# Two-layer adaptive-norm trunk: attention, gating, convolution mixing, product-key expert retrieval

A Trainium2 kernel in Tile, and a series of changes to it. Each change is traced through the code, then its result is given.

Each of two layers runs `mixing`, `retrieval` and `experts` over 256 tokens, with most activations held as regions of one SBUF tile, `arena`. Most weights arrive in the order of `Src.seq` through five `raw` slots. "whole" chunks are multiplied as fp32, and the "mat" chunks are split by `cast_step` into `hi` (ScalarE) and `lo` (VectorE), with three slots each, and queued in `ready` for `next_chunk`. `bridge` joins two stages: it updates `X`, multiplies two whole chunks while the RMS sum is formed, and hands back `outputs` and `second_pair`, which finish the first four chunks. Tile orders accesses by tile dependencies and slot releases, and the stretches under `tc.manual_schedule()` keep the written order.

## The inputs

The reference program's inputs, by name, type and shape:

~~~text
x: float32 [1, 256, 1024]
c: float32 [1, 1024]
rel_bias: float32 [32, 8]
w_ada: float32 [2, 1024, 6144]
b_ada: float32 [2, 6144]
norm1_g: float32 [2, 1024]
norm2_g: float32 [2, 1024]
w_in: float32 [2, 1024, 2048]
q_norm_g: float32 [2, 64]
k_norm_g: float32 [2, 64]
attn_sink: float32 [2, 8]
conv_w: float32 [2, 3, 256]
sgu_w: float32 [2, 4, 128, 128]
sgu_b: float32 [2, 4, 128]
out_norm_g: float32 [2, 1024]
w_out: float32 [2, 1024, 1024]
peer_wq: float32 [2, 1024, 2048]
peer_sub_keys: float32 [2, 8, 2, 128, 128]
peer_down: float32 [2, 16384, 1024]
peer_up: float32 [2, 16384, 1024]
~~~

## The kernel

This version passes the check below. Parts that the changes do not touch are left out, as marked.

~~~python
from collections import deque
from contextlib import ExitStack
import concourse.bass as bass
import concourse.tile as tile
from concourse import mybir
from concourse._compat import with_exitstack
from concourse.masks import make_identity
F32 = mybir.dt.float32
F32R = mybir.dt.float32r
F16 = mybir.dt.float16
U32 = mybir.dt.uint32
AF = mybir.ActivationFunctionType
OP = mybir.AluOpType
AX = mybir.AxisListType
P = 128
DEPTH = 2
S = 256
DC = 8
D = 1024
EPS = 1e-6
GATE_SCALE = 2.0 ** 14
NEG_FILL = -3.4028234663852886e38
V_ADA, V_N1, V_N2, V_OG, V_SINK, V_CONV, V_QG, V_KG, NVEC = 0, 48, 56, 64, 72, 80, 86, 87, 88
SH1, SC1, G1, SH2, SC2, G2 = (8 * i for i in range(6))
NP = 64
RAW = 5
AHEAD = 300
GROUPS = ("q0", "q1", "kv", "sv", "cc", "ch", "cb", "su")
IN_ORDER = ("q0", "q1", "kv", "sv", "cc", "ch", "cb", "su")
WHOLE_IN = (tuple(range(16)), (0, 1))
WHOLE_PQ = (0, 1)
WHOLE_OUT = ((), ())
OUT_ORDER = ((4, 5, 6, 7, 0, 1, 2, 3), (4, 5, 0, 1, 2, 3, 6, 7))
PLAN0 = ((6, "qk_sums v_tok"), (7, "k_norm exp"), (8, "lg00 lg01"), (9, "sm00 lg10"), (10, "sm01 lg11 sm10"), (11, "pt00 sm11 sqrt"), (12, "pt01 inv0 pt10"), (13, "pv0 ao0 sg pt11 inv1 cz"), (14, "as0 pv1 ao1 cy gs4"), (16, "an0 mix gn4 as1 gs6"), (17, "gn6"), (18, "an1"))
PLAN1 = ((6, "qk_sums v_tok"), (7, "k_norm exp"), (8, "lg00 lg01"), (9, "sm00 lg10"), (10, "sm01 lg11 sm10"), (11, "pt00 sm11 sqrt"), (12, "pt01 inv0 pt10"), (13, "pv0 ao0 sg pt11 inv1 cz"), (14, "as0 pv1 ao1 cy gs4"), (16, "an0 mix gn4 as1 gs6"), (17, "gn6"), (18, "an1"))
G_LAST = 124
FILL = 1.25
EARLY = (112, 116, 96, 100)
ADA_TAIL = 3
DVE_SQ = ()
W4_AT = 5
W4_LO = 5
SUMS_AT = 7
NG = S // 4
@with_exitstack
def hybrid_trunk(ctx: ExitStack, tc: tile.TileContext, x_in, c_in, vec_in, w_ada, w_in, w_out, w_pq,
                 keys, down, up, rel_bias, sgu_w, sgu_b, out):
    nc = tc.nc
    consts = ctx.enter_context(tc.tile_pool(name="consts", bufs=1))
    stream = ctx.enter_context(tc.tile_pool(name="stream", bufs=1))
    work = ctx.enter_context(tc.tile_pool(name="work", bufs=1))
    psum = ctx.enter_context(tc.tile_pool(name="psum", bufs=1, space=bass.MemoryType.PSUM))
    dram = ctx.enter_context(tc.tile_pool(name="dram", bufs=1, space=bass.MemoryType.DRAM))
    ident = consts.tile([P, P], F32, name="ident")
    make_identity(nc, ident)
    ones = consts.tile([P, P], F32, name="ones")
    nc.vector.memset(ones, 1.0)
    bdiag = consts.tile([P, P], F32, name="bdiag")
    nc.vector.memset(bdiag, 0.0)
    nc.vector.memset(bdiag[0:64, 0:64], 1.0)
    nc.vector.memset(bdiag[64:128, 64:128], 1.0)
    centre = consts.tile([P, P], F32, name="centre")
    nc.vector.scalar_tensor_tensor(centre, bdiag, -1.0 / 64, ident, op0=OP.mult, op1=OP.add)
    eps = consts.tile([P, 1], F32, name="eps")
    nc.vector.memset(eps, EPS)
    spare = consts.tile([P, 1], F32, name="spare")
    iota = consts.tile([P, P], F16, name="iota")
    nc.gpsimd.iota(iota, pattern=[[1, P]], base=0, channel_multiplier=0,
                   allow_small_or_imprecise_dtypes=True)
    iota4 = consts.tile([P, P, 4], F16, name="iota4")
    nc.gpsimd.iota(iota4, pattern=[[1, P], [0, 4]], base=0, channel_multiplier=0,
                   allow_small_or_imprecise_dtypes=True)
    iota16 = consts.tile([P, 16, 16], F16, name="iota16")
    nc.gpsimd.iota(iota16, pattern=[[1, 16], [0, 16]], base=0, channel_multiplier=0,
                   allow_small_or_imprecise_dtypes=True)
    vec = consts.tile([P, DEPTH, NVEC], F32, name="vec")
    nc.scalar.dma_start(vec, vec_in)
    arena = consts.tile([P, 128, S], F32, name="arena")
    flat = arena.rearrange("p a b -> p (a b)")
    hh = consts.tile([P, 2, DC, S], F32R, name="hh")
    picks = consts.tile([P, S], F32, name="picks")
    parts = consts.tile([P, 3, S], F16, name="parts")
    c_dram = dram.tile([1, D], F32, name="c_dram")
    x_dram = dram.tile([P, DC * S], F32, name="x_dram")
    def region(at, *shape):
        n = 1
        for s in shape:
            n *= s
        v = flat[:, at:at + n]
        if len(shape) == 2:
            v = v.rearrange("p (a b) -> p a b", b=shape[1])
        elif len(shape) == 3:
            v = v.rearrange("p (a b c) -> p a b c", b=shape[1], c=shape[2])
        return v
    X = region(56 * S, DC, S)
    R_P = region(0, 16, S)
    R_KN = region(16 * S, 1, S)
    R_SQ = region(17 * S, 5, S)
    R_HF = region(104 * S, DC, S)
    R_U = region(104 * S, DC, S + 1)
    R_M = region(112 * S, DC, S)
    R_RX = region(100 * S, 4, P)
    R_RB = region(96 * S, 2, 512)
    R_VT = region(23 * S, 2, P)
    R_Z = region(24 * S, 2, S + 2)
    R_CV = region(27 * S, 2, S)
    R_Y = region(29 * S, DC, S)
    R_YS = region(37 * S, DC, S)
    R_BIAS = region(45 * S, 8, S)
    R_SW = region(53 * S, 4, P)
    R_SB = region(55 * S, 2, P)
    R_L0 = region(64 * S, 8, P)
    R_L1 = region(68 * S, 8, S)
    R_PT = region(76 * S, 6, 4 * P)
    R_VN = region(88 * S, 2, 256)
    R_MX = region(92 * S, 2, S)
    R_H = region(37 * S, DC, S)
    R_QT = region(64 * S, 16, S)
    R_S = region(80 * S, 2, 16, P)
    R_KEYS = region(96 * S, 16, P)
    R_CAND = region(96 * S, 8, 80)
    R_OH = region(104 * S, 4, S).rearrange("p a b -> p (a b)").bitcast(F16).rearrange(
        "p (h i k) -> p h i k", h=8, i=16)
    R_TE = region(80 * S, 16, S).rearrange("p a b -> p (a b)").bitcast(F16).rearrange(
        "p (b h j i k) -> p b h j i k", b=2, h=8, j=2, i=16)
    R_TS = region(112 * S, 2, 8 * 32)
    R_TI = region(114 * S, 2, 8 * 32)
    R_SCR = region(116 * S, 2, 256)
    R_PK = region(118 * S, 10, P)
# ... lines 130 to 132 left out
    cact = region(123 * S, 4, S).rearrange("p a b -> p (a b)")
    nc.sync.dma_start(cact, bass.AP(tensor=c_in.tensor, offset=c_in.offset, ap=[[0, P], [1, D]]))
    nc.sync.dma_start(X, x_in)
    nc.scalar.activation(cact, cact, AF.Silu)
# ... lines 137 to 143 left out
    def dma_ahead(upto):
        while Src.loaded < min(upto, len(Src.seq)):
            kind, src, raw = Src.seq[Src.loaded]
            if kind != "early":
                raw = stream.tile([P, D], F32, name="raw", tag="raw", bufs=RAW)
            nc.sync.dma_start(raw, src)
            raws[Src.loaded] = raw
            Src.loaded += 1
    fill = deque()
    def run_fill(budget):
        Src.credit = min(budget, Src.credit + budget)
        while fill and Src.credit > 0:
            cost, fn = fill.popleft()
            fn()
            Src.credit -= cost
    def drain_fill():
        while fill:
            fill.popleft()[1]()
    def ada_chunk(layer, col, raw):
        nc.vector.scalar_tensor_tensor(raw, raw, 1.0, Src.c, op0=OP.mult, op1=OP.mult,
                                       accum_out=mods[layer][:, col:col + 1])
        n = 8
        if layer == 0 and col < G1:
            n = 1
        if (col + 1) % n == 0:
# ... lines 169 to 174 left out
    def cast_step(late=None):
        k = Src.cast
        if k >= len(Src.seq):
            return False
        dma_ahead(k + 1)
        kind, _, arg = Src.seq[k]
        raw = raws.pop(k)
        Src.cast += 1
        if kind == "ada":
            ada_chunk(arg[0], arg[1], raw)
        elif kind in ("whole", "early"):
            ready.append((raw, None))
        else:
            hi = stream.tile([P, D], F32R, name="hi", tag="hi", bufs=3)
            lo = stream.tile([P, D], F32R, name="lo", tag="lo", bufs=3)
            def low():
                if arg is None:
                    nc.vector.tensor_sub(lo, raw, hi.bitcast(F32))
                else:
                    nc.vector.scalar_tensor_tensor(lo, raw, arg, hi.bitcast(F32), op0=OP.mult,
                                                   op1=OP.subtract)
            with tc.high_priority(offset=AHEAD):
                if arg is None:
                    nc.scalar.copy(hi, raw)
                else:
                    nc.scalar.activation(hi, raw, AF.Copy, scale=arg)
                if late is None:
                    low()
                else:
                    late.append(low)
            ready.append((hi, lo))
        dma_ahead(k + RAW)
        return True
    def run_late(late):
        while late:
            late.pop(0)()
    def next_chunk(ahead=2, late=None):
        while len(ready) < 1 + ahead and cast_step(late):
            pass
        return ready.popleft()
    mods = [consts.tile([P, 48], F32, name=f"mod{i}") for i in range(DEPTH)]
    def ada(layer, groups):
        return [("ada", w_ada[layer, p], (layer, p)) for g in groups for p in range(8 * g, 8 * g + 8)]
    def mix(a, b, first=0, last=None):
        last = len(a) if last is None else last
        o, used = list(a[:first]), 0
        for n, t in enumerate(a[first:]):
            o.append(t)
            want = min(len(b), len(b) * (n + 1) // max(1, last - first))
            o += b[used:want]
            used = want
        return o + b[used:]
    def mats(src, layer, n, kind="mat"):
        return [(kind, src[layer, p], None) for p in range(n)]
    seq = []
    for layer in range(DEPTH):
        body = [("whole" if n in WHOLE_IN[layer] else "mat", w_in[layer, n], None) for n in range(16)]
        tail = [("whole" if k in WHOLE_OUT[layer] else "mat", w_out[layer, k], vec[:, layer, V_OG + k:V_OG + k + 1])
                for k in OUT_ORDER[layer]]
        if layer == 0:
# ... lines 235 to 241 left out
            body = first[:2] + body[:n] + first[2:] + mix(body[n:] + tail[:ADA_TAIL], ada(0, [2, 3, 4])) + tail[ADA_TAIL:]
        else:
            body += tail
        seq += body + [("whole" if n in WHOLE_PQ else "mat", w_pq[layer, n], None) for n in range(16)]
        dn = mats(down, layer, 128)
        seq += dn
        ups = mats(up, layer, 128)
        if layer + 1 < DEPTH:
            ups = mix(ups, ada(0, [5]) + ada(layer + 1, range(6)), 6, 120)
        seq += ups
    Src.seq = seq
    dma_ahead(RAW)
    def products(dst, w, cols, k, start, stop, **kw):
        hi, lo = w
        if lo is None:
            nc.tensor.matmul(dst, hi[:, cols], k[0], start=start, stop=stop, **kw)
            return
        nc.tensor.matmul(dst, hi[:, cols], k[0], start=start, stop=False, **kw)
        nc.tensor.matmul(dst, lo[:, cols], k[0], start=False, stop=False, **kw)
        nc.tensor.matmul(dst, hi[:, cols], k[1], start=False, stop=stop, **kw)
    def part(w, whole, d):
        return (whole[:, d, :],) if w[1] is None else (hh[:, 0, d, :S], hh[:, 1, d, :S])
    def chunk_mm(dst, w):
        for d in range(DC):
            products(dst, w, slice(d * P, (d + 1) * P), part(w, R_HF, d), d == 0, d == DC - 1)
    def bank(tag, bufs):
        return psum.tile([P, 512], F32, name=tag, tag=tag, bufs=bufs)
    def rstd(dst, ss, n):
        nc.scalar.activation(dst, ss, AF.Sqrt, scale=1.0 / n, bias=eps)
        nc.vector.reciprocal(dst, dst)
    def spread(r):
        ps = bank("g", 2)
        for b in range(2):
            nc.tensor.matmul(ps[:, b * P:(b + 1) * P], r[:, b:b + 1].to_broadcast([P, P]), ident,
                             start=True, stop=True)
        return ps
    def preload(func, after):
        nc.scalar.activation(spare, after, func, scale=0.0, bias=eps)
    def updates(acc, mod, g):
        return [lambda d=d: nc.vector.scalar_tensor_tensor(
            X[:, d, :], acc[d // 2][:, (d % 2) * S:(d % 2 + 1) * S], mod[:, g + d:g + d + 1], X[:, d, :],
            op0=OP.mult, op1=OP.add) for d in range(DC)]
    def sums(ss, d, last):
        for b in range(2):
            nc.tensor.matmul(ss[:, b:b + 1], R_YS[:, d, b * P:(b + 1) * P], ones[:, 0:1],
                             start=(d == 0 and b == 0), stop=last, skip_group_check=True)
    def inv_rms(ss):
        r = work.tile([P, 2], F32, name="rn", tag="rn", bufs=2)
        rstd(r, ss[:, :2], D)
        return spread(r)[:, :S]
    def scaled(dst, mod, sc, sh, rs, d):
        nc.vector.scalar_tensor_tensor(R_H[:, d, :], X[:, d, :], mod[:, sc + d:sc + d + 1], rs,
                                       op0=OP.mult, op1=OP.mult)
        nc.scalar.activation(dst, R_H[:, d, :], AF.Identity, bias=mod[:, sh + d:sh + d + 1])
    def first_norm():
        ss = bank("g", 2)
        for d in range(DC):
            nc.scalar.activation(R_YS[:, d, :], X[:, d, :], AF.Square)
            sums(ss, d, d == DC - 1)
        rs = inv_rms(ss)
        cast_step()
        cast_step()
        scaled(R_HF[:, 0, :], mods[0], SC1, SH1, rs, 0)
        return [lambda d=d: (cast_step(), cast_step(), scaled(R_HF[:, d, :], mods[0], SC1, SH1, rs, d)) if d else None
                for d in range(DC)]
    def bridge(layer, sc, sh, update, late):
        mod = mods[layer]
        w = [next_chunk(ahead=0)[0] for _ in range(2)]
        ps = [bank("ch", 2) for _ in range(2)]
        ss = bank("g", 2)
        nc.scalar.copy(R_U[:, :, S], mod[:, sh:sh + DC])
        def square(d):
            if d in DVE_SQ:
                nc.vector.tensor_mul(R_YS[:, d, :], X[:, d, :], X[:, d, :])
            else:
                nc.scalar.activation(R_YS[:, d, :], X[:, d, :], AF.Square)
        def multiply(d):
            for j in range(2):
                nc.tensor.matmul(ps[j][:, :S + 1], w[j][:, d * P:(d + 1) * P], R_U[:, d, :], start=(d == 0),
                                 stop=(d == DC - 1))
        for d in range(DC):
            update[d]()
        run_late(late)
        for d in range(DC):
            nc.scalar.activation(R_U[:, d, :S], X[:, d, :], AF.Copy, scale=mod[:, sc + d:sc + d + 1])
            if d:
                square(d - 1)
            if d == W4_AT:
                cast_step(late)
        square(DC - 1)
        for d in range(2, DC):
            if d == W4_LO:
                run_late(late)
            nc.vector.tensor_add(R_YS[:, d % 2, :], R_YS[:, d % 2, :], R_YS[:, d, :])
        for d in range(SUMS_AT):
            multiply(d)
        sums(ss, 0, False)
        sums(ss, 1, True)
        r = work.tile([P, 2], F32, name="rn", tag="rn", bufs=2)
        rstd(r, ss[:, :2], D)
        for d in range(SUMS_AT, DC):
            multiply(d)
        rs = spread(r)[:, :S]
        shift = work.tile([P, 2], F32, name="shift", tag="shift", bufs=2)
        y = R_M[:, 1:3, :]
        def outputs():
            nc.scalar.copy(R_M[:, 3, :], rs)
            for j in range(2):
                nc.scalar.copy(shift[:, j:j + 1], ps[j][:, S:S + 1])
                nc.vector.tensor_mul(y[:, j, :], ps[j][:, :S], R_M[:, 3, :])
            return y, shift
        def make(d):
            scaled(hh[:, 0, d, :S], mod, sc, sh, rs, d)
        def low(d):
            nc.vector.scalar_tensor_tensor(hh[:, 1, d, :S], R_H[:, d, :], mod[:, sh + d:sh + d + 1],
                                           hh[:, 0, d, :S].bitcast(F32), op0=OP.add, op1=OP.subtract)
        def second_pair(dst):
            w = [next_chunk(ahead=0), next_chunk(ahead=0)]
            make(0)
            for d in range(DC):
                if d + 1 < DC:
                    make(d + 1)
                low(d)
                for j in range(2):
                    products(dst[:, j * S:(j + 1) * S], w[j], slice(d * P, (d + 1) * P), part(w[j], None, d),
                             d == 0 and j == 0, d == DC - 1, skip_group_check=True)
        return outputs, second_pair
    def first_chunks(ps, steps):
        n = 2 * len(ps)
        w = [next_chunk(ahead=0) for _ in range(n)]
        for d in range(DC):
            steps[d]()
            for j in range(n):
                products(ps[j // 2][:, (j % 2) * S:(j % 2 + 1) * S], w[j], slice(d * P, (d + 1) * P),
                         part(w[j], R_HF, d), d == 0 and j % 2 == 0, d == DC - 1, skip_group_check=True)
    def tables(layer, after=None):
        if after is not None:
            for r in (R_BIAS, R_SW, R_SB):
                nc.scalar.copy(r[:, 0, 0:1], after)
        nc.gpsimd.dma_start(R_BIAS, rel_bias)
        nc.gpsimd.dma_start(R_SW, sgu_w[layer])
        nc.gpsimd.dma_start(R_SB, sgu_b[layer])
        nc.gpsimd.affine_select(R_SW, R_SW, pattern=[[0, 4], [1, P]], compare_op=OP.is_ge, fill=0.0,
                                base=0, channel_multiplier=-1)
        nc.gpsimd.memset(R_Z[:, :, 0:2], 0.0)
        qg = work.tile([P, 1], F32, name="qg", tag="qg", bufs=1)
        nc.vector.tensor_scalar(qg, vec[:, layer, V_QG:V_QG + 1], 0.125, None, op0=OP.mult)
        return qg
    def other_form(layer):
        if layer == 0 and len(WHOLE_IN[0]) < 16:
            for d in range(0, DC, 2):
                nc.scalar.copy(hh[:, 0, d:d + 2, :S], R_HF[:, d:d + 2, :])
                nc.vector.tensor_sub(hh[:, 1, d:d + 2, :S], R_HF[:, d:d + 2, :], hh[:, 0, d:d + 2, :S].bitcast(F32))
    def mixing(layer, qg, update=None, late=None):
        mod = mods[layer]
        def first_q(y, shift):
            b = work.tile([P, 2], F32, name="sq", tag="sq", bufs=1)
            nc.vector.tensor_scalar(b, shift, qg, None, op0=OP.mult)
            for j in range(2):
                nc.scalar.activation(R_P[:, j, :], y[:, j, :], AF.Identity, scale=qg, bias=b[:, j:j + 1])
                nc.scalar.activation(R_SQ[:, j, :], y[:, j, :], AF.Square, bias=shift[:, j:j + 1])
        def evac(n, ps):
            pair = GROUPS.index(IN_ORDER[n])
            if pair < 2:
                nc.scalar.activation(R_P[:, 2 * pair:2 * pair + 2, :].rearrange("p a b -> p (a b)"), ps,
                                     AF.Copy, scale=qg)
                nc.scalar.activation(R_SQ[:, 2 * pair:2 * pair + 2, :].rearrange("p a b -> p (a b)"), ps,
                                     AF.Square)
            else:
                nc.scalar.activation(R_P[:, 2 * pair:2 * pair + 2, :].rearrange("p a b -> p (a b)"), ps,
                                     AF.Copy)
                if pair == 2:
                    nc.scalar.activation(R_SQ[:, 4, :], ps[:, :S], AF.Square)
        rq = work.tile([P, 20], F32, name="rq", tag="rq", bufs=1)
        def qk_sums():
            ss = bank("g", 2)
            for b in range(2):
                for c in range(5):
                    at = (b * 4 + c) * 2 if c < 4 else 16 + 2 * b
                    nc.tensor.matmul(ss[:, at:at + 2], R_SQ[:, c, b * P:(b + 1) * P], bdiag[:, 0:128:64],
                                     start=True, stop=True)
            rstd(rq, ss[:, :20], 64)
        def k_norm():
            x = R_RX[:, 0:2, :]
            nc.scalar.copy(x.rearrange("p b (k i) -> p (b k) i", k=2),
                           rq[:, 16:20][:, :, None].to_broadcast([P, 4, 64]))
            ps = bank("g", 2)
            for b in range(2):
                nc.tensor.matmul(ps[:, b * P:(b + 1) * P], x[:, b, :], ident, start=True, stop=True)
            nc.vector.scalar_tensor_tensor(R_KN[:, 0, :], R_P[:, 4, :], vec[:, layer, V_KG:V_KG + 1],
                                           ps[:, :S], op0=OP.mult, op1=OP.mult)
        def v_tok():
            ps = bank("g", 2)
            for b in range(2):
                nc.tensor.transpose(ps[:, b * P:(b + 1) * P], R_P[:, 5, b * P:(b + 1) * P], ident)
            nc.scalar.copy(R_VT.rearrange("p a b -> p (a b)"), ps[:, :2 * P])
        ls = (R_L0, R_L1)
        ms = [work.tile([P, 4, 8], F32, name=f"m{b}", tag=f"m{b}", bufs=1) for b in range(2)]
        sink = vec[:, layer, V_SINK:V_SINK + 8]
        def logits(b, kv):
            w = P if b == 0 else S
            per = 512 // w
            rows = slice(64 * kv, 64 * kv + 64)
            for c0 in range(0, 4, per):
                ps = bank("acc", 4)
                for c in range(c0, c0 + per):
                    nc.tensor.matmul(ps[:, (c - c0) * w:(c - c0 + 1) * w],
                                     R_P[rows, c, b * P:(b + 1) * P], R_KN[rows, 0, :w],
                                     start=True, stop=True)
# ... lines 451 to 467 left out
        def p_trans(b, kv):
            for sb in range(b + 1):
                ps = bank("acc", 4)
                for c in range(4):
                    nc.tensor.transpose(ps[:, c * P:(c + 1) * P], ls[b][:, 4 * kv + c, sb * P:(sb + 1) * P],
                                        ident)
                at = kv if b == 0 else 2 + 2 * sb + kv
                nc.scalar.copy(R_PT[:, at, :], ps)
        pvs = {}
        def pv(b, kv):
            if kv == 0:
                pvs[b] = bank("acc", 4)
            rows = slice(64 * kv, 64 * kv + 64)
            for sb in range(b + 1):
                at = kv if b == 0 else 2 + 2 * sb + kv
                nc.tensor.matmul(pvs[b][rows, :], R_VT[:, sb, rows], R_PT[:, at, :], start=(sb == 0),
                                 stop=(sb == b))
        def inv_sum(b):
            nc.scalar.copy(R_RX.rearrange("p c (k i) -> p c k i", k=2),
                           ms[b][:, 3, :].rearrange("p (k c) -> p c k", k=2)[:, :, :, None]
                           .to_broadcast([P, 4, 2, 64]))
            ps = bank("g", 2)
            for c in range(4):
                nc.tensor.matmul(ps[:, c * P:(c + 1) * P], R_RX[:, c, :], ident, start=True, stop=True)
            nc.scalar.copy(R_RB[:, b, :], ps)
        def attn_out(b):
            t = slice(b * P, (b + 1) * P)
            y = R_Y[:, 0:4, t]
            nc.vector.tensor_mul(y, pvs[b].rearrange("p (c t) -> p c t", c=4),
                                 R_RB[:, b, :].rearrange("p (c t) -> p c t", c=4))
            nc.scalar.activation(R_YS[:, 0:4, t], y, AF.Square)
        def attn_sums(b):
            t = slice(b * P, (b + 1) * P)
            ps = bank("g", 2)
            for c in range(4):
                nc.tensor.matmul(ps[:, 0:1], R_YS[:, c, t], ones[:, 0:1], start=(c == 0), stop=(c == 3))
            r = work.tile([P, 1], F32, name="ra", tag="ra", bufs=2)
            rstd(r, ps[:, 0:1], 512)
            return r
        def whole_norm(chunks, t, r):
            for c in chunks:
                nc.vector.scalar_tensor_tensor(R_M[:, c, t], R_Y[:, c, t], vec[:, layer, V_OG + c:V_OG + c + 1],
                                               r, op0=OP.mult, op1=OP.mult)
# ... lines 511 to 524 left out
        def sgu_norm():
# ... lines 526 to 531 left out
            st = work.tile([P, 8], F32, name="st", tag="st", bufs=1)
# ... lines 533 to 552 left out
        def conv_z():
            nc.vector.tensor_mul(R_Z[:, :, 2:], R_P[:, 8:10, :], R_P[:, 10:12, :])
            for c in range(2):
                wv = lambda j: vec[:, layer, V_CONV + 3 * c + j:V_CONV + 3 * c + j + 1]
                nc.vector.tensor_scalar(R_CV[:, c, :], R_Z[:, c, 0:S], wv(0), None, op0=OP.mult)
                for j in (1, 2):
                    nc.vector.scalar_tensor_tensor(R_CV[:, c, :], R_Z[:, c, j:j + S], wv(j), R_CV[:, c, :],
                                                   op0=OP.mult, op1=OP.add)
        def conv_y():
            nc.vector.tensor_mul(R_Y[:, 4:6, :], R_CV, R_P[:, 12:14, :])
        def group_sums(a):
            nc.scalar.activation(R_YS[:, a:a + 2, :], R_Y[:, a:a + 2, :], AF.Square)
            ps = bank("g", 2)
            for b in range(2):
                for c in range(a, a + 2):
                    nc.tensor.matmul(ps[:, b:b + 1], R_YS[:, c, b * P:(b + 1) * P], ones[:, 0:1],
                                     start=(c == a), stop=(c == a + 1))
            r = work.tile([P, 2], F32, name="rg", tag="rg", bufs=2)
            rstd(r, ps[:, :2], 256)
            return r
        def group_norm(a, r):
            ps = spread(r)[:, :S]
            if a in WHOLE_OUT[layer]:
                whole_norm(range(a, a + 2), slice(0, S), ps)
                return
            cs = slice(a, a + 2)
            nc.vector.tensor_mul(R_YS[:, cs, :], R_Y[:, cs, :], ps[:, None, :].to_broadcast([P, 2, S]))
            nc.scalar.copy(hh[:, 0, cs, :S], R_YS[:, cs, :])
            nc.vector.tensor_sub(hh[:, 1, cs, :S], R_YS[:, cs, :], hh[:, 0, cs, :S].bitcast(F32))
        bufs = {}
        def chunk(n):
            if n % 2 == 0:
                bufs[n // 2] = bank("ch", 2)
            chunk_mm(bufs[n // 2][:, (n % 2) * S:(n % 2 + 1) * S], next_chunk())
        got = {}
        def keep(name, fn, *args):
            return lambda: got.__setitem__(name, fn(*args))
# ... lines 590 to 607 left out
        def run_tasks(at):
            for name in plan.get(at, ()):
                tasks[name]()
# ... lines 611 to 632 left out
        run_tasks(16)
        acc = [bank("acc", 4) for _ in range(4)]
        late = []
        for n, k in enumerate(OUT_ORDER[layer]):
            if n == 4:
                nc.gpsimd.dma_start(R_KEYS, keys[layer])
            if n < 7:
                w = next_chunk()
            else:
                manual.enter_context(tc.manual_schedule())
                w = next_chunk()
                cast_step()
                cast_step(late)
            for d in range(DC):
                products(acc[d // 2][:, (d % 2) * S:(d % 2 + 1) * S], w, slice(d * P, (d + 1) * P),
                         part(w, R_M, k), n == 0 and d % 2 == 0, n == 7, skip_group_check=True)
            if n < 7:
                run_tasks(17 + n)
        return updates(acc, mod, G1), late
    def retrieval(layer, update, late):
        def top_keys(b, hp):
            s = R_S[:, b, hp, :]
            v = R_TS[:, b, hp * 16:(hp + 1) * 16]
            ix = R_TI[:, b, hp * 16:(hp + 1) * 16].bitcast(U32)
            scr = R_SCR[:, hp % 2, :P]
            nc.vector.max(out=v[:, :8], in_=s)
            nc.vector.max_index(out=ix[:, :8], in_max=v[:, :8], in_values=s)
            nc.vector.match_replace(out=scr, in_to_replace=v[:, :8], in_values=s, imm_value=NEG_FILL)
            nc.vector.max(out=v[:, 8:], in_=scr)
            nc.vector.max_index(out=ix[:, 8:], in_max=v[:, 8:], in_values=scr)
# ... lines 663 to 668 left out
        def expand(b, h):
            t = R_TI[:, b, h * 32:(h + 1) * 32].bitcast(U32).rearrange("p (j i) -> p j i", j=2)
            nc.gpsimd.tensor_copy(R_TE[:, b, h], t[:, :, :, None].to_broadcast([P, 2, 16, 16]))
        def cand(b):
            ts = R_TS[:, b].rearrange("p (h j k) -> p h j k", h=8, j=2)
            nc.vector.tensor_tensor(R_CAND[:, :, 0:16], ts[:, :, 0, 0:1].to_broadcast([P, 8, 16]),
                                    ts[:, :, 1, :], op=OP.add)
            nc.vector.tensor_tensor(R_CAND[:, :, 16:72].rearrange("p h (i k) -> p h i k", i=7),
                                    ts[:, :, 0, 1:8][:, :, :, None].to_broadcast([P, 8, 7, 8]),
                                    ts[:, :, 1, 0:8][:, :, None, :].to_broadcast([P, 8, 7, 8]), op=OP.add)
            nc.vector.tensor_tensor(R_CAND[:, :, 72:80], ts[:, :, 0, 8:16],
                                    ts[:, :, 1, 0:1].to_broadcast([P, 8, 8]), op=OP.add)
        def top_cand(h):
            s = R_CAND[:, h, :]
            v = best[:, h * 16:(h + 1) * 16]
            ix = pos[:, h * 16:(h + 1) * 16].bitcast(U32)
            scr = R_SCR[:, h % 2, :80]
            nc.vector.max(out=v[:, :8], in_=s)
            nc.vector.max_index(out=ix[:, :8], in_max=v[:, :8], in_values=s)
            nc.vector.match_replace(out=scr, in_to_replace=v[:, :8], in_values=s, imm_value=NEG_FILL)
            nc.vector.max(out=v[:, 8:], in_=scr)
            nc.vector.max_index(out=ix[:, 8:], in_max=v[:, 8:], in_values=scr)
# ... lines 691 to 704 left out
        def match(j):
            r = rank[:, j].rearrange("p (h k) -> p h k", h=8)
            nc.vector.tensor_tensor(R_OH, r[:, :, None, :].to_broadcast([P, 8, 16, 16]),
                                    iota16[:, None, :, :].to_broadcast([P, 8, 16, 16]), op=OP.is_equal)
        def times(b, j):
            nc.vector.tensor_tensor(R_OH, R_OH, R_TE[:, b, :, j], op=OP.mult)
        def total(j):
            for n in (8, 4, 2):
                nc.vector.tensor_add(R_OH[:, :, :n], R_OH[:, :, :n], R_OH[:, :, n:2 * n])
            nc.vector.tensor_add(sel[:, j, :].rearrange("p (h k) -> p h k", h=8), R_OH[:, :, 0], R_OH[:, :, 1])
        def gate():
            bv = best.rearrange("p (h k) -> p h k", h=8)
            g = sel[:, 2, :].rearrange("p (h k) -> p h k", h=8)
            nc.vector.tensor_sub(g, bv, bv[:, :, 0:1].to_broadcast([P, 8, 16]))
            nc.scalar.activation(sel[:, 2, :], sel[:, 2, :], AF.Exp)
            nc.vector.tensor_reduce(red[:, :8], g, op=OP.add, axis=AX.X)
            nc.vector.reciprocal(red[:, :8], red[:, :8])
            nc.vector.tensor_mul(g, g, red[:, :8][:, :, None].to_broadcast([P, 8, 16]))
        def to_picks(b):
            ps = bank("g", 2)
            for j in range(3):
                nc.tensor.transpose(ps[:, j * P:(j + 1) * P], sel[:, j, :], ident)
            t = slice(b * P, (b + 1) * P)
            nc.vector.tensor_copy(picks[:, t], ps[:, 0:P])
            nc.scalar.copy(parts[:, 0, t], ps[:, P:2 * P])
            g = ps[:, 2 * P:3 * P]
            nc.scalar.activation(parts[:, 1, t], g, AF.Copy, scale=GATE_SCALE)
            nc.vector.scalar_tensor_tensor(parts[:, 2, t], g, GATE_SCALE, parts[:, 1, t],
                                           op0=OP.mult, op1=OP.subtract)
        def scores(pair):
            ps = bank("g", 2)
            for b in range(2):
                for j in range(2):
                    hp = 2 * pair + j
                    at = (2 * b + j) * P
                    nc.tensor.matmul(ps[:, at:at + P], R_QT[:, hp, b * P:(b + 1) * P],
                                     R_KEYS[:, hp, :], start=True, stop=True)
            nc.scalar.copy(R_S[:, :, 2 * pair:2 * pair + 2, :].rearrange("p b h n -> p b (h n)"),
                           ps.rearrange("p (b n) -> p b n", b=2))
            for j in range(2):
                for b in range(2):
                    hp = 2 * pair + j
                    fill.append((1.0, lambda b=b, hp=hp: top_keys(b, hp)))
        outputs, second_pair = bridge(layer, SC2, SH2, update, late)
        ps = bank("acc", 4)
        second_pair(ps)
        y, shift = outputs()
        for i in range(2):
            nc.scalar.activation(R_QT[:, i, :], y[:, i, :], AF.Identity, bias=shift[:, i:i + 1])
        nc.gpsimd.dma_start(x_dram, X.rearrange("p a b -> p (a b)"))
        preload(AF.Gelu, R_H[:, DC - 1, 0:1])
        manual.close()
        for pair in range(1, 8):
            if pair > 1:
                ps = bank("ch", 2)
                for j in range(2):
                    chunk_mm(ps[:, j * S:(j + 1) * S], next_chunk())
                    run_fill(FILL)
            nc.scalar.copy(R_QT[:, 2 * pair:2 * pair + 2, :].rearrange("p a b -> p (a b)"), ps)
            scores(pair - 1)
        def rest():
            scores(7)
            for b in range(2):
                for h in range(8):
                    fill.append((0.0, lambda b=b, h=h: expand(b, h)))
            for b in range(2):
                fill.append((0.7, lambda b=b: cand(b)))
                for h in range(8):
                    fill.append((0.8, lambda h=h: top_cand(h)))
                fill.append((1.6, ranks))
                for j in range(2):
                    fill.append((1.2, lambda j=j: match(j)))
                    fill.append((1.2, lambda b=b, j=j: times(b, j)))
                    fill.append((1.3, lambda j=j: total(j)))
                fill.append((1.0, gate))
                fill.append((0.5, lambda b=b: to_picks(b)))
        return rest
    def experts(layer, rest):
        onehots = {}
        def make_onehots(g):
            oh = work.tile([P, 4, P, 4], F16, name="oh", tag="oh", bufs=2)
# ... lines 786 to 794 left out
        def gate_mm(g):
            oh = onehots.pop(g)
            ps = bank("g", 2)
            for i in range(4):
                dst = ps[:, i * P:(i + 1) * P]
                nc.tensor.matmul(dst, oh[:, 0, :, i], oh[:, 2, :, i], start=True, stop=False)
                nc.tensor.matmul(dst, oh[:, 0, :, i], oh[:, 3, :, i], start=False, stop=True)
            return ps
        def gate_use(g, ps, done):
            v = ps.rearrange("p (t i) -> p i t", t=4)
            a = arena[:, :, 4 * g:4 * g + 4]
            if done:
                nc.vector.scalar_tensor_tensor(a[:, :done], a[:, :done], 1.0 / GATE_SCALE, v[:, :done],
                                               op0=OP.mult, op1=OP.mult)
            if done < 128:
                nc.scalar.activation(a[:, done:], v[:, done:], AF.Copy, scale=1.0 / GATE_SCALE)
        def act(pair, ps, tdone):
            i = 2 * pair
            v = ps.rearrange("p (i t) -> p i t", i=2)
            if tdone < S:
                nc.scalar.activation(arena[:, i:i + 2, tdone:], v[:, :, tdone:], AF.Gelu)
            if tdone:
                tmp = work.tile([P, 2, S], F32, name="gt", tag="gt", bufs=1)
                nc.scalar.activation(tmp[:, :, :tdone], v[:, :, :tdone], AF.Gelu)
                return tmp
            return None
        def act_use(pair, tmp, tdone):
            if tmp is not None:
                i = 2 * pair
                a = arena[:, i:i + 2, :tdone]
                nc.vector.tensor_mul(a, a, tmp[:, :, :tdone])
        splits = {}
        def split(pair):
            i = 2 * pair
            src = arena[:, i:i + 2, :]
            slot = slice(2 * (pair % 4), 2 * (pair % 4) + 2)
            hi, lo = hh[:, 0, slot, :S], hh[:, 1, slot, :S]
            nc.scalar.copy(hi, src)
            nc.vector.tensor_sub(lo, src, hi.bitcast(F32))
            splits[pair] = (hi, lo)
        def combine(layer, late):
            qg = None
            acc = [bank("acc", 4) for _ in range(4)]
            if layer + 1 < DEPTH:
                Src.c = work.tile([P, D], F32, name="cb", tag="oh", bufs=2)
                nc.gpsimd.dma_start(Src.c, bass.AP(tensor=c_dram.tensor, offset=c_dram.offset,
                                                   ap=[[0, P], [1, D]]))
            split(0)
            split(1)
            for i in range(128):
                if i % 2 == 0 and i // 2 + 2 < NP:
                    split(i // 2 + 2)
                uh, ul = next_chunk()
                if i == 127 and layer + 1 < DEPTH:
                    cast_step()
                    cast_step(late)
                wh, wl = splits[i // 2]
                rh, rl = wh[:, i % 2, :], wl[:, i % 2, :]
                for d in range(DC):
                    dst = acc[d // 2][:, (d % 2) * S:(d % 2 + 1) * S]
                    a, b = uh[:, d * P:(d + 1) * P], ul[:, d * P:(d + 1) * P]
                    nc.tensor.matmul(dst, a, rh, start=(i == 0 and d % 2 == 0), stop=False,
                                     skip_group_check=True)
                    nc.tensor.matmul(dst, a, rl, start=False, stop=False, skip_group_check=True)
                    nc.tensor.matmul(dst, b, rh, start=False, stop=(i == 127), skip_group_check=True)
                if i == 120 and layer + 1 < DEPTH:
                    preload(AF.Sqrt, arena[:, i, 0:1])
                if i == 68:
                    nc.gpsimd.dma_start(X.rearrange("p a b -> p (a b)"), x_dram)
                if i == 72 and layer + 1 < DEPTH:
                    qg = tables(layer + 1)
            return acc, qg
        gdone = 0
        made = 0
        waiting = []
        pend = None
        start = None
        for i in range(128):
            pair, j = divmod(i, 2)
            if j == 0:
                ps = bank("ch", 2)
            chunk_mm(ps[:, j * S:(j + 1) * S], next_chunk())
            if pend is not None:
                act_use(*pend)
                pend = None
            while waiting:
                g, gp = waiting.pop(0)
                gate_use(g, gp, 2 * pair)
                gdone = g + 1
            if start is None:
                run_fill(FILL)
            if i == 0:
                rest()
            if start is None and not fill:
                start = i + 1
                make_onehots(0)
# ... lines 891 to 893 left out
            elif start is not None:
                want = min(NG, -(-NG * (i + 1 - start) // (G_LAST - start)))
                while sent < want and len(waiting) < 2:
                    waiting.append((sent, gate_mm(sent)))
                    sent += 1
# ... lines 899 to 901 left out
            if j == 1:
                tdone = 4 * gdone
                pend = (pair, act(pair, ps, tdone), tdone)
        if pend is not None:
            act_use(*pend)
# ... lines 907 to 909 left out
        manual.enter_context(tc.manual_schedule())
        late = []
        acc, qg = combine(layer, late)
        return updates(acc, mods[layer], G2), late, qg
    manual = ExitStack()
    update, late, qg = None, None, None
    for layer in range(DEPTH):
        update, late = mixing(layer, qg, update, late)
        rest = retrieval(layer, update, late)
        update, late, qg = experts(layer, rest)
    for d in range(DC):
        update[d]()
# ... lines 922 to 924 left out
def _t5_buckets():
    import numpy as np
    n = np.arange(256)
    large = np.floor(np.log(np.maximum(n, 1) / 16.0) / np.log(128 / 16.0) * 16 + 1e-9).astype(np.int64) + 16
    return np.where(n < 16, n, np.minimum(large, 31))
def kernel(**inputs):
# ... lines 931 to 935 left out
    L = DEPTH
    def cols(v):
        return v.reshape(v.shape[0], -1, P).transpose(0, 2, 1)
# ... lines 939 to 941 left out
    su = np.arange(1536, 1792)
    cb, cc, ch = (np.arange(768 + 256 * i, 1024 + 256 * i) for i in range(3))
    groups = dict(zip(GROUPS, (q_perm[:256], q_perm[256:], np.arange(512, 768), sv, cc, ch, cb, su)))
    in_perm = np.concatenate([groups[g] for g in IN_ORDER])
    def tiles(w):
        k, n = w.shape[1:]
        return np.ascontiguousarray(
            w.reshape(L, DC, P, n // P, P).transpose(0, 3, 2, 1, 4)).reshape(L, n // P, P, D)
# ... lines 950 to 979 left out
    args = [nc.dram_tensor(k, v.shape, mybir.dt.from_np(v.dtype), kind="ExternalInput").ap()
            for k, v in arrays.items()]
    args.append(nc.dram_tensor("out_t", (P, DC, S), F32, kind="ExternalOutput").ap())
# ... lines 983 to 988 left out
~~~

## The check

Each version is built for the chip and then run in the instruction-level simulator with its race detector on. The run must end, and the outputs must be finite and agree with the reference within bounds. A version can fail by a data race (a PSUM bank conflict among them), a semaphore race, a deadlock, NaN or inf, wrong values, a read of memory that it has not written, or a refusal by the build. The simulator fills memory that was never written with NaN and refuses most reads of bytes that still belong to an earlier tile. Tile gives a tile its slot at its first write; tiles of one tag take their slots in the order in which the code first writes them, while other ready work may be reordered; a deadlock over slots is found when the kernel is built.

## Change 1, to the kernel above

~~~diff
--- before.py
+++ after.py
@@ -37,10 +37,10 @@
 FILL = 1.25
 EARLY = (112, 116, 96, 100)
 ADA_TAIL = 3
-DVE_SQ = ()
-W4_AT = 5
-W4_LO = 5
-SUMS_AT = 7
+DVE_SQ = (6, 7)
+LATE_AT = 7
+W4_AT = 3
+W4_LO = 6
 NG = S // 4
 @with_exitstack
 def hybrid_trunk(ctx: ExitStack, tc: tile.TileContext, x_in, c_in, vec_in, w_ada, w_in, w_out, w_pq,
@@ -315,37 +315,28 @@
                 nc.vector.tensor_mul(R_YS[:, d, :], X[:, d, :], X[:, d, :])
             else:
                 nc.scalar.activation(R_YS[:, d, :], X[:, d, :], AF.Square)
-        def multiply(d):
-            for j in range(2):
-                nc.tensor.matmul(ps[j][:, :S + 1], w[j][:, d * P:(d + 1) * P], R_U[:, d, :], start=(d == 0),
-                                 stop=(d == DC - 1))
         for d in range(DC):
             update[d]()
-        run_late(late)
+            if d == LATE_AT:
+                run_late(late)
         for d in range(DC):
             nc.scalar.activation(R_U[:, d, :S], X[:, d, :], AF.Copy, scale=mod[:, sc + d:sc + d + 1])
             if d:
                 square(d - 1)
-            if d == W4_AT:
-                cast_step(late)
+            for j in range(2):
+                nc.tensor.matmul(ps[j][:, :S + 1], w[j][:, d * P:(d + 1) * P], R_U[:, d, :], start=(d == 0),
+                                 stop=(d == DC - 1))
         square(DC - 1)
         for d in range(2, DC):
-            if d == W4_LO:
-                run_late(late)
             nc.vector.tensor_add(R_YS[:, d % 2, :], R_YS[:, d % 2, :], R_YS[:, d, :])
-        for d in range(SUMS_AT):
-            multiply(d)
         sums(ss, 0, False)
         sums(ss, 1, True)
-        r = work.tile([P, 2], F32, name="rn", tag="rn", bufs=2)
-        rstd(r, ss[:, :2], D)
-        for d in range(SUMS_AT, DC):
-            multiply(d)
-        rs = spread(r)[:, :S]
+        rs = inv_rms(ss)
+        late = []
         shift = work.tile([P, 2], F32, name="shift", tag="shift", bufs=2)
         y = R_M[:, 1:3, :]
+        nc.scalar.copy(R_M[:, 3, :], rs)
         def outputs():
-            nc.scalar.copy(R_M[:, 3, :], rs)
             for j in range(2):
                 nc.scalar.copy(shift[:, j:j + 1], ps[j][:, S:S + 1])
                 nc.vector.tensor_mul(y[:, j, :], ps[j][:, :S], R_M[:, 3, :])
@@ -362,6 +353,10 @@
                 if d + 1 < DC:
                     make(d + 1)
                 low(d)
+                if d == W4_AT:
+                    cast_step(late)
+                if d == W4_LO:
+                    run_late(late)
                 for j in range(2):
                     products(dst[:, j * S:(j + 1) * S], w[j], slice(d * P, (d + 1) * P), part(w[j], None, d),
                              d == 0 and j == 0, d == DC - 1, skip_group_check=True)
@@ -754,14 +749,17 @@
         nc.gpsimd.dma_start(x_dram, X.rearrange("p a b -> p (a b)"))
         preload(AF.Gelu, R_H[:, DC - 1, 0:1])
         manual.close()
-        for pair in range(1, 8):
-            if pair > 1:
-                ps = bank("ch", 2)
-                for j in range(2):
-                    chunk_mm(ps[:, j * S:(j + 1) * S], next_chunk())
-                    run_fill(FILL)
+        nc.scalar.copy(R_QT[:, 3, :], ps[:, :S])
+        scores(0)
+        scores(1)
+        for pair in range(2, 8):
+            ps = bank("ch", 2)
+            for j in range(2):
+                chunk_mm(ps[:, j * S:(j + 1) * S], next_chunk())
+                run_fill(FILL)
             nc.scalar.copy(R_QT[:, 2 * pair:2 * pair + 2, :].rearrange("p a b -> p (a b)"), ps)
-            scores(pair - 1)
+            if pair > 2:
+                scores(pair - 1)
         def rest():
             scores(7)
             for b in range(2):
@@ -844,10 +842,7 @@
             for i in range(128):
                 if i % 2 == 0 and i // 2 + 2 < NP:
                     split(i // 2 + 2)
-                uh, ul = next_chunk()
-                if i == 127 and layer + 1 < DEPTH:
-                    cast_step()
-                    cast_step(late)
+                uh, ul = next_chunk(late=late if i == 127 else None)
                 wh, wl = splits[i // 2]
                 rh, rl = wh[:, i % 2, :], wl[:, i % 2, :]
                 for d in range(DC):
~~~

The change moves the `bridge` multiplies into the `R_U` loop, shifts the next chunk's cast into `second_pair`, and rearranges the first score steps of `retrieval` and the last chunk fetch of `combine`. Two things are to be checked: whether every `lo` that `second_pair` multiplies is written before its products, and whether `R_QT[:, 2, :]` and `R_QT[:, 3, :]` hold their own chunks when `scores(1)` reads them.

Before `retrieval`, `mixing` runs chunk 2's `low` inside `cast_step()` and defers chunk 3's; `run_late(late)` at `LATE_AT = 7` issues it in `bridge`, ahead of `second_pair`. After `combine`, whose cast at `i == 127` takes a whole chunk, `second_pair` itself casts chunks 2 and 3 through `next_chunk(ahead=0)` with `late=None`, so each `low` runs at once. Chunk 4, cast at `W4_AT = 3`, gets its `low` at `W4_LO = 6` and is read only later. Every `lo` precedes its products.

`bridge` took chunks 0 and 1, so `second_pair` puts chunk 2 in `ps[:, :S]` and chunk 3 in `ps[:, S:]`. The only copy is `nc.scalar.copy(R_QT[:, 3, :], ps[:, :S])`: chunk 2 lands in row 3, and `ps[:, S:]` is never read. The loop starts at pair 2 and writes rows 4 to 15, so nothing in `retrieval` writes `R_QT[:, 2, :]`. That row is slab 66 of `arena`, part of `R_L0`, which `p_trans` read as attention weights.

`scores(1)` reads `hp` 2 and 3, multiplying old attention data and the wrong chunk by the keys. Retrieval head 1 picks wrong experts in both layers, with finite values.

Verdict: it gives wrong values.

Result: the version gave wrong values.

~~~text
output 0 (1, 256, 1024): relative error 3.330e-01 (under 2e-2 is asked for); farthest at (0, 250, 573): 1.9741648435592651 for -11.423605918884277
~~~

## Change 2, to the kernel above

~~~diff
--- before.py
+++ after.py
@@ -344,8 +344,8 @@
         rs = spread(r)[:, :S]
         shift = work.tile([P, 2], F32, name="shift", tag="shift", bufs=2)
         y = R_M[:, 1:3, :]
+        nc.scalar.copy(R_M[:, 3, :], rs)
         def outputs():
-            nc.scalar.copy(R_M[:, 3, :], rs)
             for j in range(2):
                 nc.scalar.copy(shift[:, j:j + 1], ps[j][:, S:S + 1])
                 nc.vector.tensor_mul(y[:, j, :], ps[j][:, :S], R_M[:, 3, :])
~~~

The change moves the copy of `rs` into `R_M[:, 3, :]` out of `outputs` to the point in `bridge` just after `rs` is computed. Two things are to be checked: whether nothing still needs, or later overwrites, the bytes of `R_M[:, 3, :]` between the copy and `outputs`, and whether the earlier scalar copy can wait for the `spread` matmuls without closing a cycle of engine waits.

`R_M` is `region(112 * S, DC, S)`, so `R_M[:, 3, :]` is slab 115 of `arena`. `R_U` spans 8 × 257 elements from slab 104 and ends 8 elements into slab 112. Between the copy and `outputs`, `second_pair` writes `R_H` (slabs 37 to 44), `hh` and a PSUM bank. `R_TI` covers slab 115, but `top_keys` is queued by `scores`, after `outputs()`. Earlier, `part(w, R_M, k)` returns `hh` because `WHOLE_OUT` is empty, and `split` reads slab 115 in `combine`, ahead of `bridge`. The row is free when copied and intact when `outputs` reads it.

The copy follows `spread(r)`, whose two matmuls need `r` and `ident`; `r` comes from `sums`, a Sqrt and a reciprocal, all issued earlier, as are the `multiply` calls ahead of it on the TensorE. In `retrieval` the next scalar instruction is the Identity of `make(0)`, which reads `R_H` formed from the same `rs`, so the scalar queue already waited there. The two `next_chunk(ahead=0)` calls only pop.

The copy takes no slot, and `make(7)` still reads the bank of `rs` later, so no bank is held longer. Every wait points backwards.

Verdict: it passes the check.

Result: the version passed the check.

## Change 3, on top of change 2

~~~diff
--- before.py
+++ after.py
@@ -37,10 +37,10 @@
 FILL = 1.25
 EARLY = (112, 116, 96, 100)
 ADA_TAIL = 3
-DVE_SQ = ()
-W4_AT = 5
-W4_LO = 5
-SUMS_AT = 7
+DVE_SQ = (6, 7)
+LATE_AT = 7
+W4_AT = 3
+W4_LO = 6
 NG = S // 4
 @with_exitstack
 def hybrid_trunk(ctx: ExitStack, tc: tile.TileContext, x_in, c_in, vec_in, w_ada, w_in, w_out, w_pq,
@@ -315,33 +315,24 @@
                 nc.vector.tensor_mul(R_YS[:, d, :], X[:, d, :], X[:, d, :])
             else:
                 nc.scalar.activation(R_YS[:, d, :], X[:, d, :], AF.Square)
-        def multiply(d):
-            for j in range(2):
-                nc.tensor.matmul(ps[j][:, :S + 1], w[j][:, d * P:(d + 1) * P], R_U[:, d, :], start=(d == 0),
-                                 stop=(d == DC - 1))
         for d in range(DC):
             update[d]()
-        run_late(late)
+            if d == LATE_AT:
+                run_late(late)
         for d in range(DC):
             nc.scalar.activation(R_U[:, d, :S], X[:, d, :], AF.Copy, scale=mod[:, sc + d:sc + d + 1])
             if d:
                 square(d - 1)
-            if d == W4_AT:
-                cast_step(late)
+            for j in range(2):
+                nc.tensor.matmul(ps[j][:, :S + 1], w[j][:, d * P:(d + 1) * P], R_U[:, d, :], start=(d == 0),
+                                 stop=(d == DC - 1))
         square(DC - 1)
         for d in range(2, DC):
-            if d == W4_LO:
-                run_late(late)
             nc.vector.tensor_add(R_YS[:, d % 2, :], R_YS[:, d % 2, :], R_YS[:, d, :])
-        for d in range(SUMS_AT):
-            multiply(d)
         sums(ss, 0, False)
         sums(ss, 1, True)
-        r = work.tile([P, 2], F32, name="rn", tag="rn", bufs=2)
-        rstd(r, ss[:, :2], D)
-        for d in range(SUMS_AT, DC):
-            multiply(d)
-        rs = spread(r)[:, :S]
+        rs = inv_rms(ss)
+        late = []
         shift = work.tile([P, 2], F32, name="shift", tag="shift", bufs=2)
         y = R_M[:, 1:3, :]
         nc.scalar.copy(R_M[:, 3, :], rs)
@@ -362,6 +353,10 @@
                 if d + 1 < DC:
                     make(d + 1)
                 low(d)
+                if d == W4_AT:
+                    cast_step(late)
+                if d == W4_LO:
+                    run_late(late)
                 for j in range(2):
                     products(dst[:, j * S:(j + 1) * S], w[j], slice(d * P, (d + 1) * P), part(w[j], None, d),
                              d == 0 and j == 0, d == DC - 1, skip_group_check=True)
~~~

The change folds the `bridge` multiplies into the `R_U` loop, calls `inv_rms`, puts two squares on the vector engine, and moves one `cast_step` with its `run_late` into `second_pair`. Two things are to be checked: whether a `hi` slot is free at `W4_AT` while `second_pair` holds two chunks, and whether every deferred `low` runs before `late` is rebound or its `lo` is read.

In `mixing`, `n == 7` leaves whole chunks 0 and 1 in `ready`, then casts chunks 2 and 3. The three `hi` slots hold the last `w_out` chunk and chunks 2 and 3. `bridge` no longer casts, so `W4_AT = 3` asks for chunk 4's slot. The last `w_out` chunk is read only by products issued before `updates` is returned; each `update[d]` reads the `acc` bank they finish, and `R_U` reads the updated `X`. That slot is free, whatever chunks 2 and 3 still need from `make(4)` to `make(7)`.

Chunk 2's `low` ran inside the caller's `cast_step()`. Chunk 3's lies in the caller's list, which `run_late(late)` empties after `update[7]`. Only later does `late = []` rebind the name, and `second_pair` sees the new list. Chunk 4's `low` enters it at `d == 3` and runs at `d == 6`; its `lo` is first read by `chunk_mm`, after `second_pair`. No `low` is lost or late.

The arithmetic stays: two squares change engine, `inv_rms` repeats `rstd` and `spread`, and each multiply follows the activation that writes its `R_U[:, d, :S]`, with column `S` copied beforehand.

Verdict: it passes the check.

Result: the version passed the check.

## Change 4, on top of change 3

~~~diff
--- before.py
+++ after.py
@@ -353,10 +353,6 @@
                 if d + 1 < DC:
                     make(d + 1)
                 low(d)
-                if d == W4_AT:
-                    cast_step(late)
-                if d == W4_LO:
-                    run_late(late)
                 for j in range(2):
                     products(dst[:, j * S:(j + 1) * S], w[j], slice(d * P, (d + 1) * P), part(w[j], None, d),
                              d == 0 and j == 0, d == DC - 1, skip_group_check=True)
~~~

The change removes the `cast_step(late)` and `run_late(late)` calls from the loop of `second_pair`, leaving the next chunk to be cast by a later `next_chunk`. Two things are to be checked: whether later `next_chunk` calls still return the chunks in `Src.seq` order with both `hi` and `lo` written, and whether the `low` deferred by the caller still runs before `second_pair` multiplies its `lo`.

After `second_pair` pops chunks 2 and 3, `ready` is empty and `Src.cast` stands at chunk 4. In `retrieval` the next request is `chunk_mm(..., next_chunk())` for pair 2; with `ahead=2` it calls `cast_step` three times, for chunks 4, 5 and 6, and `popleft` returns 4. Since `late` is `None` there, `low()` runs directly after each `hi` copy. Of three `hi` slots, chunk 4 takes the one freed by the last `w_out` chunk, and chunks 5 and 6 take those of chunks 2 and 3. The products that free these are issued earlier, and their `make` and `low` inputs are issued earlier too. Order, contents and slots hold.

The caller's list carries one entry, chunk 3's `low`, appended by `cast_step(late)`; chunk 2's ran inside `cast_step()`. In `bridge`, `run_late(late)` fires at `d == LATE_AT`, 7, the last pass of the update loop, so it is issued before `late = []` and before any product of `second_pair`. The removed `run_late` served only the new list, which now stays empty.

`low(d)` remains, so `hh[:, 1, d, :S]` is still written before `products` reads it.

Verdict: it passes the check.

Result: the version passed the check.

## Change 5, to the kernel above

~~~diff
--- before.py
+++ after.py
@@ -362,6 +362,10 @@
                 if d + 1 < DC:
                     make(d + 1)
                 low(d)
+                if d == W4_AT:
+                    cast_step(late)
+                if d == W4_LO:
+                    run_late(late)
                 for j in range(2):
                     products(dst[:, j * S:(j + 1) * S], w[j], slice(d * P, (d + 1) * P), part(w[j], None, d),
                              d == 0 and j == 0, d == DC - 1, skip_group_check=True)
~~~

The change adds a `cast_step(late)` and a `run_late(late)` to the loop of `second_pair`, keeping those already in `bridge`. Two things are to be checked: whether the added cast can obtain one of the three `hi` slots without waiting for products that need a later `make(d)`, and whether each `low` appended to `late` runs exactly once, before its `lo` is read.

On entering `retrieval`, `mixing` has cast chunks 2 and 3 of `w_pq`, and `bridge` casts chunk 4 at `W4_AT = 5`: three of three `hi` slots. `second_pair` pops 2 and 3; chunk 4 waits in `ready` for `next_chunk()` in the pair loop, after `second_pair`. At `d == 5` the added `cast_step(late)` issues `nc.scalar.copy(hi, raw)` for chunk 5, needing a fourth slot. Chunks 2 and 3 are read by `products` up to `d == 7`, which need `hh[:, 0, 7, :S]` from `make(7)`. The loop issues `make(7)` at `d == 6`, behind that copy under `tc.manual_schedule()`, and the Trainium skill's PSUM page makes ScalarE's queue strict FIFO.

Each `low` is in order: `bridge` empties `late` of chunk 3's and chunk 4's, and chunk 5's is appended and run at `d == 5`, since `W4_LO` is also 5.

The circle closes at `hi`: the copy waits for the `d == 7` products, they wait for `make(7)`, and it waits behind the copy. Chunk 5's `raw` is never consumed, so chunks 5 to 9 fill five slots and chunk 10 cannot load; `outputs` never frees both `ch` banks.

Verdict: it deadlocks.

Result: the version deadlocked.

~~~text
DeadlockException: Deadlock detected!
Tile raw_1184 (needed by I-1185, InstDMACopy from kernel.py::149) is waiting for a slot of tag 'raw' (without tag= or offset=, a tile's tag is its name) of pool 'stream' (bufs=5); all of that tag's slots are held by raw_1042, raw_1137, raw_978, raw_984, raw_989.
Tile ch_1179 (needed by I-1186, InstMatmult from kernel.py::259) is waiting for a slot of tag 'ch' (without tag= or offset=, a tile's tag is its name) of pool 'psum' (bufs=2); all of that tag's slots are held by ch_1015, ch_1016.
Tile hi_1134 (needed by I-1136, InstTensorCopy from kernel.py::198) is waiting for a slot of tag 'hi' (without tag= or offset=, a tile's tag is its name) of pool 'stream' (bufs=3); all of that tag's slots are held by hi_1039, hi_980, hi_986.
[cut]
~~~

## Change 6, on top of change 2

~~~diff
--- before.py
+++ after.py
@@ -362,6 +362,10 @@
                 if d + 1 < DC:
                     make(d + 1)
                 low(d)
+                if d == W4_AT:
+                    cast_step(late)
+                if d == W4_LO:
+                    run_late(late)
                 for j in range(2):
                     products(dst[:, j * S:(j + 1) * S], w[j], slice(d * P, (d + 1) * P), part(w[j], None, d),
                              d == 0 and j == 0, d == DC - 1, skip_group_check=True)
~~~

With `R_M[:, 3, :]` already copied before `outputs`, the change adds `cast_step(late)` at `W4_AT` and `run_late(late)` at `W4_LO` inside `second_pair`, beside the calls in `bridge`. Two things are to be checked: whether the `late` list captured by `second_pair` holds only the newly deferred `low`, and whether the `hi` and `lo` slots suffice for all chunks live at that point.

In this base `bridge` never rebinds `late`, so `second_pair` sees the caller's list. `run_late(late)` after the updates pops chunk 3's `low`; the cast at `W4_AT = 5` appends chunk 4's, and `run_late(late)` at `W4_LO = 5` in the add loop pops that. The list is empty when `second_pair` starts, and holds only chunk 5's `low` at its `d == 5`, where it also runs.

`hi` and `lo` have `bufs=3`. Chunks 2 and 3 are `w` in `second_pair`, and chunk 4 sits in `ready` until the pair loop of `retrieval`. Chunk 5's `nc.scalar.copy(hi, raw)` therefore finds three of three `hi` slots held. Chunk 4's products come after the whole loop; chunks 2 and 3 are released by the products at `d == 7`. Those read `hh[:, 0, 7, :S]`, whose activation in `make(7)` is issued at `d == 6`, behind the copy on the in-order scalar queue.

So the copy waits for products that wait for an activation queued after it. `lo` is equally full, but its first write reads the new `hi`. Behind this stall, `raw` keeps chunks 5 to 9 and the two `ch` banks wait for `outputs`.

Verdict: it deadlocks.

Result: the version deadlocked.

~~~text
DeadlockException: Deadlock detected!
Tile raw_1184 (needed by I-1185, InstDMACopy from kernel.py::149) is waiting for a slot of tag 'raw' (without tag= or offset=, a tile's tag is its name) of pool 'stream' (bufs=5); all of that tag's slots are held by raw_1042, raw_1138, raw_978, raw_984, raw_989.
Tile ch_1179 (needed by I-1186, InstMatmult from kernel.py::259) is waiting for a slot of tag 'ch' (without tag= or offset=, a tile's tag is its name) of pool 'psum' (bufs=2); all of that tag's slots are held by ch_1015, ch_1016.
Tile hi_1135 (needed by I-1137, InstTensorCopy from kernel.py::198) is waiting for a slot of tag 'hi' (without tag= or offset=, a tile's tag is its name) of pool 'stream' (bufs=3); all of that tag's slots are held by hi_1039, hi_980, hi_986.
[cut]
~~~
